# A change to a kernel

A Trainium2 kernel in raw Bass. Each change is traced through the code before it is run; then its result is given, and at the end why.

## The inputs

From the reference program:

~~~python
D_MODEL = 1024
BATCH = 1
SEQ = 256
DEPTH = 2
D_MIX = D_MODEL
CONV_CH = D_MIX // 2
SGU_CH = D_MIX - CONV_CH
CONV_GROUPS = 8
SGU_HEADS = 4
SGU_HEAD_DIM = SGU_CH // SGU_HEADS
CONV_WIDTH = 31
CHUNK = 128
D_IN = 2 * CONV_CH + 2 * SGU_CH
D_FF = 2816
N_EXPERTS = 8
TOP_K = 2
N_DENSE = (DEPTH + 1) // 2
N_MOE = DEPTH // 2
EPS = 1e-6
DEPTH_2 = 1
N_META = 16
BLOCK = 128
PAD = BLOCK - N_META
HEAD_DIM = 64
SB_HEADS = 8
SB_WIDTH = SB_HEADS * HEAD_DIM
SWA_Q_HEADS = 16
SWA_KV_HEADS = 2
SWA_GROUP = SWA_Q_HEADS // SWA_KV_HEADS
SWA_WIDTH = SWA_Q_HEADS * HEAD_DIM
SWA_KV_WIDTH = SWA_KV_HEADS * HEAD_DIM
WINDOW = 128
ROPE_THETA = 10000.0
RMS_EPS = 1e-6
SPLITS = (SB_WIDTH, SB_WIDTH, SB_WIDTH, SWA_WIDTH, SWA_KV_WIDTH, SWA_KV_WIDTH, SB_WIDTH, SWA_WIDTH, D_MODEL, D_MODEL)
IN_COLS = sum(SPLITS)
_drawn_inputs = setup_inputs
def setup_inputs(seed=0):
    out = dict(first_inputs(seed))
    for name, value in second_inputs(seed + 1).items():
        if name != "x":
            out[name + "_2"] = value
    return out
def setup_inputs(seed=0):
    import zlib
    import numpy as np
    out = dict(_drawn_inputs(seed))
    spreads = {}
    factors = {'conv_nb': 3.478,
     'sgu_nb': 3.863,
     'norm_gain_2': 7.977,
     'attn_sinks_2': 8.0,
     'final_norm_gain_2': 2.707}
    for name, (base, spread) in spreads.items():
        noise = np.random.default_rng([zlib.crc32(name.encode()), seed]).standard_normal(out[name].shape)
        drawn = base * np.exp(spread * noise) if base else spread * noise
        out[name] = __import__('jax').numpy.asarray(drawn.astype(out[name].dtype))
    for name, factor in factors.items():
        out[name] = (out[name] * factor).astype(out[name].dtype)
    return out
~~~

## The kernel

This version passes the check below. Parts that the changes do not touch are left out, as marked.

~~~python
import numpy as np
import concourse.bass as bass
from concourse import mybir
F32 = mybir.dt.float32
F32R = mybir.dt.float32r
BF16 = mybir.dt.bfloat16
I32 = mybir.dt.int32
ALU = mybir.AluOpType
ACT = mybir.ActivationFunctionType
AX = mybir.AxisListType
P = 128
T = 256
NB = T // P
D = 1024
KT = D // P
# ... lines 16 to 20 left out
FF = 2816
FT = FF // P
NE = 8
EPS = 1e-6
ITEMS = NE + (2 * T) // (P + 1)
NEG = -1e30
RAWS, SPLITS = 4, 3
RAWSB = 3
# ... lines 29 to 36 stand in the diff
BCH_IN, BCH_SB, BCH_SW, BCH_OUT = 20, 2, 4, 4
Q2W = 320
META = 16
HD = 64
# ... lines 41 to 44 left out
O_SBQ, O_SBK, O_SBV, O_SWQ = 0, 512, 1024, 1536
# ... lines 46 to 49 left out
def constants():
    i = np.arange(P)
    ident = np.eye(P)
    iota = np.tile(i[None, :], (P, 1))
    small = np.concatenate([ident, iota], 1)
# ... lines 55 to 63 left out
    mix = np.concatenate([causal, centre, mean8.reshape(P, -1), spread8.reshape(P, -1)], 1)
    before = (i[:, None] < i[None, :]).astype(float)
    e = np.arange(NE)
    earlier = np.tile((e[None, :] < e[:, None]).astype(float).reshape(1, -1), (P, 1))
    route = np.concatenate([before, np.ones((P, P)), earlier, np.tile(e[None, :], (P, 1))], 1)
# ... lines 69 to 74 left out
    half = HD // 2
    inv = np.float32(10000.0) ** (-np.arange(half, dtype=np.float32) / half)
    def angles(pos):
        a = pos.astype(np.float32)[:, None] * inv.astype(np.float32)[None, :]
        c, s = np.cos(a), np.sin(a)
        return np.concatenate([c, c], 1), np.concatenate([-s, s], 1)
    parts = [upto, -np.ones((P, P)), sbmask, np.concatenate([meta, own], 1), np.concatenate([prev, own], 1)]
# ... lines 82 to 89 stand in the diff
    def nbytes(shape, dt):
        return (int(np.prod(shape[1:])) * size[dt] + 31) // 32 * 32
    def place(name, shape, dt, cursor=None):
        cur = at if cursor is None else cursor
        t = nc.alloc_sbuf_tensor_at(name, list(shape), dt, offset=cur[0])
        cur[0] += nbytes(shape, dt)
        return t
    ring_at = at[0]
    raw = place("raw", [P, RAWS, SLOT], F32)
    high = place("high", [P, SPLITS, SLOT], F32R)
    low = place("low", [P, SPLITS, SLOT], F32R)
# ... lines 101 to 107 left out
    xT_hi = place("xT_hi", [P, KT, T], F32R)
    xT_lo = place("xT_lo", [P, KT, T], F32R)
    gain = place("gain", [P, D], F32)
    small = place("small", [P, 2 * P], F32)
    ident, iota = small[:, 0:P], small[:, P:2 * P]
    eps = place("eps", [P, 1], F32)
# ... lines 114 to 122 stand in the diff
    assert R0 + 56320 <= nc.sbuf_usable_end, (R0, nc.sbuf_usable_end)
    xn = nc.alloc_sbuf_tensor_at("xn", [P, NB, D], F32, offset=R0)
    cur = [R0 + 8192]
# ... lines 126 to 151 left out
    cur = [R0]
# ... lines 153 to 156 left out
    cur = [R0]
    eT_hi = place("eT_hi", [P, FT, P], F32R, cur)
    eT_lo = place("eT_lo", [P, FT, P], F32R, cur)
    eh = place("eh", [P, FF], F32, cur)
# ... lines 161 to 170 stand in the diff
    earlier = croute[:, 2 * P:2 * P + NE * NE].rearrange("p (a b) -> p a b", a=NE)
    number = croute[:, 2 * P + NE * NE:]
    router = place("router", [P, KT, NE], F32, cur)
    router_hi = place("router_hi", [P, KT, NE], F32R, cur)
    router_lo = place("router_lo", [P, KT, NE], F32R, cur)
    assert cur[0] <= nc.sbuf_usable_end
    cur = [R0 + 22528]
# ... lines 178 to 181 left out
    chosen = place("chosen", [P, NB, NE], F32, cur)
    top = place("top", [P, NB], F32, cur)
    share = place("share", [P, NB, NE], F32, cur)
    total = place("total", [P, NB], F32, cur)
    place_in = place("place_in", [P, NB, NE], F32, cur)
    crowd = place("crowd", [P, NE], F32, cur)
    crowds = place("crowds", [P, NE, NE], F32, cur)
# ... lines 189 to 195 stand in the diff
    mT_lo = place("mT_lo", [P, KT, P], F32R, spare)
# ... lines 197 to 200 left out
    cur = [R0]
# ... lines 202 to 221 left out
    cur = [work]
# ... lines 223 to 237 left out
    cur = [gates_at]
# ... lines 239 to 243 left out
    ps = nc.alloc_psum_tensor("ps", [P, 8, 512], F32)
    TP = (4, 5)
    DOWN = (6, 7, 0, 1)
    def f(t):
        return t.bitcast(F32)
    def sem(name):
        return nc.alloc_semaphore(name)
    w_landed = [sem(f"w_landed{s}") for s in range(RAWS)]
    hi_made, lo_made, w_used = sem("hi_made"), sem("lo_made"), sem("w_used")
    wb_landed = [sem(f"wb_landed{s}") for s in range(RAWSB)]
# ... lines 254 to 260 stand in the diff
    sumsq_made = [sem(f"sumsq_made{b}") for b in range(NB)]
# ... lines 262 to 281 left out
    router_hi_made, router_lo_made = sem("router_hi_made"), sem("router_lo_made")
# ... lines 283 to 300 stand in the diff
    def mixer_source(l, j):
        if j < 8:
            q, kh = Z_ORDER[j // 2], j % 2
# ... lines 304 to 313 left out
    wg_v = a["moe_wg"].rearrange("l e (t p) n -> (l e) p t n", p=P)
    wu_v = a["moe_wu"].rearrange("l e (t p) n -> (l e) p t n", p=P)
# ... lines 316 to 325 stand in the diff
    def slot_view(ring, s, rows, width, kt=None):
        return ring[:, s, 0:rows * width].rearrange("p (t n) -> p t n", t=rows)
    def load(sp, c, src):
        if c >= RAWS:
            sp.wait_ge(lo_made, c - RAWS + 1)
        rows, width = src.shape[1], src.shape[2]
        sp.dma_start(slot_view(raw, c % RAWS, rows, width), src).then_inc(w_landed[c % RAWS], 16)
    def load_item(sp, i, j, src):
        sp.wait_ge(lo_made, chunk(i, j - RAWS + 1))
        rows, width = src.shape[1], src.shape[2]
        sp.dma_start(slot_view(raw, j % RAWS, rows, width), src).then_inc(w_landed[j % RAWS], 16)
# ... lines 337 to 360 left out
    def three(out, xh, xl, wh, wl, first, last):
        nc.tensor.matmul(out, xh, wh, start=first, stop=False)
        nc.tensor.matmul(out, xh, wl, start=False, stop=False)
        return nc.tensor.matmul(out, xl, wh, start=False, stop=last)
    def row_product(hT, lT, tiles, s, acc_of, blocks, first, last, rings=None, done=None):
        hr, lr = rings or (high, low)
        wh, wl = (slot_view(r, s, len(tiles), D) for r in (hr, lr))
# ... lines 368 to 380 left out
        for n, t in enumerate(tiles):
            for b in range(blocks):
# ... lines 383 to 393 stand in the diff
    xm_landed, meta_sum, meta_std, meta_made = sem("xm_landed"), sem("meta_sum"), sem("meta_std"), sem("meta_made")
# ... lines 395 to 414 left out
    META_TILES = {1: (192, 320, 0), 2: (0, 320, 128), 3: (0, 320, 448), 4: (0, 256, 768), 8: (0, 256, 1024)}
    META_ORDER = sorted(META_TILES)
    SBO, SWO = O_SBQ, O_SWQ
# ... lines 418 to 433 left out
    def second_loads(sp, n_items):
# ... lines 435 to 438 left out
        for c in range(BCH_IN + BCH_SB + BCH_SW + BCH_OUT):
            if c >= RAWSB:
                sp.wait_ge(blo_made, c - RAWSB + 1)
# ... lines 442 to 448 left out
            sp.dma_start(slot_view(rawb, c % RAWSB, src.shape[1], src.shape[2]), src).then_inc(wb_landed[c % RAWSB], 16)
        for b in range(NB):
            sp.wait_ge(xn_made, 2 * NORMS - 1 + b)
# ... lines 452 to 460 stand in the diff
        pool.wait_ge(second_landed, 32)
        pool.tensor_copy(sbm[:, :], csec[:, 2 * P:3 * P]).then_inc(masks_made, 1)
        pool.tensor_copy(swm[:, :, :], csec[:, 3 * P:7 * P].rearrange("p (b n) -> p b n", b=NB)).then_inc(masks_made, 1)
        pool.tensor_copy(identb[:, :], ident).then_inc(masks_made, 1)
    def second_scalar(act, n_items, prepare, norm_std, xt_high):
        steps = [0]
        def step(ins):
            steps[0] += 1
            ins.then_inc(act_steps, 1)
            act.wait_ge(act_steps, steps[0])
        made = [0]
        def high_upto(c):
            while made[0] <= min(c, 29):
                c1 = made[0]
                act.wait_ge(wb_landed[c1 % RAWSB], 16 * (c1 // RAWSB + 1))
                if c1 >= SPLITS:
                    act.wait_ge(bw_used, c1 - SPLITS + 1)
                n = words_b(c1)
# ... lines 479 to 485 stand in the diff
        nc.scalar.activation(xm_junk[:, :], xm[:, :], ACT.Square, accum_out=meta_s[:, 0:1]).then_inc(meta_sum, 1)
        act.wait_ge(meta_sum, 1)
        nc.scalar.activation(meta_s[:, 1:2], meta_s[:, 0:1], ACT.Sqrt, bias=eps[0:META, 0:1], scale=1.0 / D).then_inc(meta_std, 1)
# ... lines 489 to 494 left out
        nc.scalar.activation(mT_hi[:, :, 0:META], ps[:, 2, 0:KT * META].rearrange("p (t n) -> p t n", t=KT),
                             ACT.Copy).then_inc(mt_hi_made, 1)
# ... lines 497 to 614 left out
    def second_vector(dve, n_items, step, norm_sum, norm_apply, xt_low):
        made = [0]
        def low_upto(c):
            while made[0] <= min(c, 29):
                c1 = made[0]
                dve.wait_ge(bhi_made, c1 + 1)
                n = words_b(c1)
# ... lines 622 to 628 stand in the diff
        dve.wait_ge(meta_std, 1)
        dve.wait_ge(gain_b_landed, 16)
        step(nc.vector.reciprocal(meta_s[:, 2:3], meta_s[:, 1:2]))
        nc.vector.scalar_tensor_tensor(xm[:, :], xm[:, :], meta_s[:, 2:3], gain_b[0:META, :], ALU.mult, ALU.mult).then_inc(meta_made, 1)
# ... lines 633 to 642 left out
        for q in range(9):
            low_upto(q + 2)
            if q in META_TILES:
                lo, hi, to = META_TILES[q]
# ... lines 647 to 651 left out
        half = HD // 2
# ... lines 653 to 1021 left out
    with nc.Block() as block:
        @block.sync
        def _(sp):
            for b in range(NB):
                sp.dma_start(x[:, b, :], a["x"][0, b * P:b * P + P, :]).then_inc(x_landed[b], 16)
            sp.dma_start(gain[:, :], a["norm_mix"][0:1, :].to_broadcast([P, D])).then_inc(gain_landed[0], 16)
            sp.dma_start(small[:, :], a["c_small"]).then_inc(small_landed, 16)
            c = 0
            for l in range(2):
                for j in range(MIX_CHUNKS):
                    load(sp, c, mixer_source(l, j))
                    c += 1
                if l == 0:
# ... lines 1035 to 1045 stand in the diff
            with sp.Fori(NE, ITEMS) as i:
# ... lines 1047 to 1052 stand in the diff
        def _(pool):
            def load_gain(n, src):
                pool.wait_ge(xn_made, 2 * n)
                pool.dma_start(gain[:, :], src.to_broadcast([P, D])).then_inc(gain_landed[1], 16)
            def load_mix(l):
                rows = rows16[:, :]
                pool.dma_start(cmix[:, :], a["c_mix"]).then_inc(mix_landed, 16)
# ... lines 1060 to 1091 left out
            pool.wait_ge(mix_landed, 16 * 18)
            diagonals(1)
# ... lines 1094 to 1099 stand in the diff
        def _(act):
            made = [0]
# ... lines 1102 to 1217 left out
            for b in range(NB):
                nc.scalar.activation(xn_hi[:, b, :], xn[:, b, :], ACT.Copy).then_inc(xs_hi, 1)
# ... lines 1220 to 1276 stand in the diff
            made = [0]
# ... lines 1278 to 1282 left out
            def step(ins):
                steps[0] += 1
                ins.then_inc(dve_steps, 1)
                dve.wait_ge(dve_steps, steps[0])
# ... lines 1287 to 1323 left out
            def mixer(l):
# ... lines 1325 to 1341 left out
                def conv(first_tap, last_tap):
                    for k in range(first_tap, last_tap):
                        for n, t in enumerate(DVE_TILES, base + len(DVE_TILES) * k):
# ... lines 1345 to 1349 left out
                            else:
                                dve.wait_ge(conv_step, n - len(DVE_TILES) + 1)
                                ins = nc.vector.scalar_tensor_tensor(yT[:, t, :], src, w, yT[:, t, :], ALU.mult, ALU.add)
# ... lines 1353 to 1371 left out
                for b in range(NB):
                    dve.wait_ge(sp_filled, 2 * l + b + 1)
                    dve.wait_ge(u_made, 2 * l + b + 1)
                    for hh in range(SH):
                        part = u[:, b, hh * P:hh * P + P]
                        ins = nc.vector.scalar_tensor_tensor(part, ps[:, b, hh * P:hh * P + P], cols[:, hh:hh + 1], part,
# ... lines 1378 to 1393 left out
                for m in range(2):
                    dve.wait_ge(rb_filled, 2 * l + m + 1)
                    dve.wait_ge(yc_made, 2 * l + m + 1)
                    nc.vector.tensor_tensor(yT[:, 2 * m:2 * m + 2, :], yT[:, 2 * m:2 * m + 2, :],
                                            ps[:, 3 - m, :].rearrange("p (t n) -> p t n", t=2), ALU.mult).then_inc(yn_made, 1)
                for m in range(2):
                    dve.wait_ge(cat_hi, 4 * l + 3 + m)
                    nc.vector.tensor_tensor(xT_lo[:, 2 * m:2 * m + 2, :], sq[:, 2 * m:2 * m + 2, :],
# ... lines 1402 to 1407 stand in the diff
                dve.wait_ge(x_landed[b], 16)
                norm_apply(0, xn, b)
# ... lines 1410 to 1415 left out
            for j in range(FFN_CHUNKS):
                low_upto(c0 + min(j + 2, FFN_CHUNKS + 1))
                if j < 16 and j % 2 == 1:
                    q = j // 2
                    for b in range(NB):
                        dve.wait_ge(w_used, MIX_CHUNKS + 2 * q + 2)
                        dve.wait_ge(silu_made, 2 * q + b + 1)
                        part = h[:, b, (q % 4) * TW:(q % 4) * TW + TW]
# ... lines 1424 to 1450 left out
            nc.vector.tensor_scalar(chosen[:, :, :], rank[:, :, :], 1.5, None, ALU.is_lt).then_inc(chosen_made, 1)
# ... lines 1452 to 1456 left out
            step(nc.vector.tensor_tensor(share[:, :, :], share[:, :, :],
                                         total[:, :].rearrange("p (b o) -> p b o", o=1).to_broadcast([P, NB, NE]), ALU.mult))
            dve.wait_ge(places_ready, 1)
            step(nc.vector.scalar_tensor_tensor(place_in[:, :, :], ps[:, 1, 0:NB * NE].rearrange("p (b e) -> p b e", b=NB), 1.0,
# ... lines 1461 to 1554 stand in the diff
                item(i, low_item)
            dve.wait_ge(routed, 1)
            n_items = dve.value_load(plan[0:1, 3:4], min_val=NE - 1, max_val=ITEMS - 1) + 1
# ... lines 1558 to 1567 stand in the diff
            def norm_transposes(n, tn, b):
# ... lines 1569 to 1706 left out
            for d in range(8):
                c = c0 + 16 + d
                pe.wait_ge(lo_made, c + 1)
                tiles = down_tiles(d)
# ... lines 1711 to 1728 left out
            nc.tensor.matmul(ps[:, 1, NE:2 * NE], before, chosen[:, 1, :], start=True, stop=False)
            nc.tensor.matmul(ps[:, 1, NE:2 * NE], ones, chosen[:, 0, :], start=False, stop=True)
            nc.tensor.matmul(ps[:, 1, 2 * NE:3 * NE], ones, chosen[:, 0, :], start=True, stop=False)
# ... lines 1732 to 1804 stand in the diff
            pe.wait_ge(routed, 1)
            n_items = pe.value_load(plan[0:1, 3:4], min_val=NE - 1, max_val=ITEMS - 1) + 1
# ... lines 1807 to 1815 stand in the diff
        "meta_tokens_2", "norm_gain_2", "w_in_2", "w_branch_sb_2", "w_branch_swa_2", "w_out_2", "attn_sinks_2",
# ... lines 1817 to 1831 left out
~~~

## The check

Each version is built for the chip and then run in the instruction-level simulator with its race detector on. The run must end, and the outputs must be finite and agree with the reference within bounds. A version can fail by a data race, a semaphore race, a deadlock, NaN or inf, wrong values, a read of memory that it has not written, or a refusal by the build. The simulator fills memory that was never written with NaN and refuses most reads of bytes that still belong to an earlier tile.

## Change 1, to the kernel above

~~~diff
--- before.py
+++ after.py
@@ -29,8 +29,10 @@
 SLOT = 3072
 MIX_CHUNKS = 12
 FFN_CHUNKS = 24
-GW = 704
 TW = 352
+HALF = FF // 2
+HT = FT // 2
+PIECES = ((0, 512), (512, 1024), (1024, HALF))
 LAYER_CHUNKS = MIX_CHUNKS + FFN_CHUNKS
 MOE0 = LAYER_CHUNKS + MIX_CHUNKS
 SLOTB = 2560
@@ -82,8 +84,9 @@
     for pos in (META + i, META + P + i, i):
         parts += angles(pos)
     second = np.concatenate(parts, 1)
+    zero = np.zeros((1, D))
     return {k: np.ascontiguousarray(v, dtype=np.float32) for k, v in
-            dict(c_small=small, c_mix=mix, c_route=route, c_second=second).items()}
+            dict(c_small=small, c_mix=mix, c_route=route, c_second=second, c_zero=zero).items()}
 def model_program(nc, a, out):
     at = [((nc.sbuf_base + 63) // 64) * 64]
     size = {F32: 4, F32R: 4, I32: 4, BF16: 2}
@@ -114,9 +117,10 @@
     sumsq = place("sumsq", [P, NB], F32)
     std = place("std", [P, NB], F32)
     rstd = place("rstd", [P, NB], F32)
-    items = place("items", [P, ITEMS + 1, 4], F32)
-    now = place("now", [P, 2], F32)
-    gates_now = place("gates_now", [P, 2], F32)
+    row_of = place("row_of", [P, 2, NB], F32)
+    row_idx = place("row_idx", [P, 2, NB], I32)
+    row_gate = place("row_gate", [P, 2, NB], F32)
+    turn = place("turn", [P, 2], F32)
     unused = place("unused", [P, 24], F32)
     plan = place("plan", [P, 4], I32)
     R0 = at[0]
@@ -161,10 +165,19 @@
     xn_hi = place("xn_hi", [P, NB, D], F32R, cur)
     xn_lo = place("xn_lo", [P, NB, D], F32R, cur)
     pick = place("pick", [P, NB, P], F32R, cur)
-    drop = place("drop", [P, NB, P], F32R, cur)
     assert cur[0] <= nc.sbuf_usable_end, cur
-    xe_hi, eo_hi = (xT_hi[:, 4 * n:4 * n + 4, :].rearrange("p a b -> p (a b)") for n in range(2))
-    xe_lo, eo_lo = (xT_lo[:, 4 * n:4 * n + 4, :].rearrange("p a b -> p (a b)") for n in range(2))
+    xe_hi = xT_hi[:, 0:4, :].rearrange("p a b -> p (a b)")
+    xe_lo = xT_lo[:, 0:4, :].rearrange("p a b -> p (a b)")
+    cur = [R0 + 33792]
+    second_at = [cur[0]]
+    xg = place("xg", [P, D], F32, cur)
+    eo = place("eo", [P, D], F32, cur)
+    y_first = place("y_first", [P, NB, D], F32, cur)
+    y_second = place("y_second", [P, NB, D], F32, second_at)
+    assert cur[0] <= nc.sbuf_usable_end, cur
+    xs = nc.dram_tensor("xs", ((ITEMS + 1) * P, D), F32, kind="Internal").ap()
+    ys = nc.dram_tensor("ys", (ITEMS * P, D), F32, kind="Internal").ap()
+    xs_v, ys_v = (t.rearrange("(i p) n -> i p n", p=P) for t in (xs, ys))
     cur = [nc.sbuf_usable_end // 32 * 32 - 2112]
     croute = place("croute", [P, 2 * P + NE * NE + NE], F32, cur)
     before, ones = croute[:, 0:P], croute[:, P:2 * P]
@@ -189,7 +202,11 @@
     crowd_at = place("crowd_at", [P, NE], F32, cur)
     which = place("which", [P, 3, NE], F32, cur)
     planf = place("planf", [P, 4], F32, cur)
-    dots = place("dots", [P, 3, 5, NE], F32, cur)
+    dots = place("dots", [P, 3, NE], F32, cur)
+    over = place("over", [P, NB, NE], F32, cur)
+    shift = place("shift", [P, NE], F32, cur)
+    dest = place("dest", [P, NB, NE], F32, cur)
+    same = place("same", [P, NB, NE], F32, cur)
     assert cur[0] <= R0 + 22528 + 11264, cur
     meta_kv = place("meta_kv", [P, 1280], F32, spare)
     mT_hi = place("mT_hi", [P, KT, P], F32R, spare)
@@ -254,7 +271,7 @@
     bhi_made, blo_made, bw_used = sem("bhi_made"), sem("blo_made"), sem("bw_used")
     x_landed = [sem(f"x_landed{b}") for b in range(NB)]
     gain_landed = [sem("gain0_landed"), sem("gain_landed")]
-    region_free = sem("region_free")
+    region_free, pool_steps = sem("region_free"), sem("pool_steps")
     small_landed, gain_b_landed = sem("small_landed"), sem("gain_b_landed")
     mix_landed, route_landed, second_landed = sem("mix_landed"), sem("route_landed"), sem("second_landed")
     eps_made = sem("eps_made")
@@ -283,18 +300,26 @@
     logits_ready, logit_made, expo_made = sem("logits_ready"), sem("logit_made"), sem("expo_made")
     chosen_made, places_ready, routed = sem("chosen_made"), sem("places_ready"), sem("routed")
     xs_hi, xs_lo = sem("xs_hi"), sem("xs_lo")
-    now_made, pick_made = sem("now_made"), sem("pick_made")
+    pick_made, rows_made = sem("pick_made"), sem("rows_made")
+    g0_filled, g0_hi, g0_freed = sem("g0_filled"), sem("g0_hi"), sem("g0_freed")
+    xs_zero, ys_zero, xs_landed, xg_landed = sem("xs_zero"), sem("ys_zero"), sem("xs_landed"), sem("xg_landed")
+    eo_made, eo_landed, y_landed, moe_added = sem("eo_made"), sem("eo_landed"), sem("y_landed"), sem("moe_added")
     tp_filled, tp_hi, tp_freed = sem("tp_filled"), sem("tp_hi"), sem("tp_freed")
     esilu_made, emult_made = sem("esilu_made"), sem("emult_made")
-    eo_hi_made, eo_lo_made = sem("eo_hi_made"), sem("eo_lo_made")
     Z_ORDER = (1, 0, 3, 2)
     DVE_TILES = (0, 1, 3)
     PE_TILE = 2
     OUT_ROWS = (4, 6, 0, 2)
     def down_tiles(d):
         return range(3 * d, min(3 * d + 3, FT))
+    def half_tiles(d):
+        first = HT * (d // 4) + 3 * (d % 4)
+        return range(first, min(first + 3, HT * (d // 4 + 1)))
     def words(c):
-        j = (c - MOE0) % FFN_CHUNKS if c >= MOE0 else c % LAYER_CHUNKS - MIX_CHUNKS
+        if c >= MOE0:
+            j = (c - MOE0) % FFN_CHUNKS
+            return 2 * HALF if j < 16 else D * len(half_tiles(j - 16))
+        j = c % LAYER_CHUNKS - MIX_CHUNKS
         if j < 0:
             return 2048
         return 8 * TW if j < 16 else D * len(down_tiles(j - 16))
@@ -316,10 +341,11 @@
     wd_v = a["moe_wd"].rearrange("l e (t p) n -> (l e) p t n", p=P)
     def expert_source(e, j):
         if j < 16:
-            g, kh = j // 4, j % 2
-            w = wg_v if j % 4 < 2 else wu_v
-            return w[e, :, 4 * kh:4 * kh + 4, g * GW:g * GW + GW]
-        t = down_tiles(j - 16)
+            g, k = j // 4, 2 * (j % 4)
+            w = wg_v if g % 2 == 0 else wu_v
+            first = HALF * (g // 2)
+            return w[e, :, k:k + 2, first:first + HALF]
+        t = half_tiles(j - 16)
         return wd_v[e, :, t[0]:t[-1] + 1, :]
     def chunk(i, j):
         return MOE0 + FFN_CHUNKS * i + j
@@ -383,11 +409,12 @@
                 mm = products(n, t, b)
         return mm
     BATCHES = ((0, 4), (4, 8), (8, 11), (11, 15), (15, 19), (19, 22))
-    BATCH_GROUPS = (1, 2, 2, 3, 4, 4)
-    GATHER_AFTER = {19: (0, 1), 21: (2, 3)}
-    AFTER_T = {6: 0, 9: 1, 10: 2, 13: 3, 17: 4, 18: 5}
+    BATCH_BANKS = (6, 7, 6, 0, 1, 0)
+    FILLS = 8
+    X_AFTER = {20: (0, 1), 21: (1, 0)}
+    AFTER_T = {9: 0, 10: 1, 11: 2, 17: 3, 18: 4, 19: 5}
     def fill_no(i, pos):
-        return 16 * i + pos
+        return FILLS * i + pos
     def batch_of(tile):
         return next(n for n, (lo, hi) in enumerate(BATCHES) if lo <= tile < hi)
     NORMS = 7
@@ -452,9 +479,9 @@
             sp.dma_start(out[0, b * P:b * P + P, :], xn[:, b, :]).then_inc(out_written, 16)
         sp.wait_ge(out_written, 32)
     def second_small_loads(pool):
-        pool.wait_ge(region_free, 1)
         pool.memset(f(mT_hi[:, :, :]), 0.0).then_inc(mt_zero, 1)
         pool.memset(f(mT_lo[:, :, :]), 0.0).then_inc(mt_zero, 1)
+        pool.wait_ge(region_free, 1)
         pool.memset(sbkTm[:, :, :, :], 0.0).then_inc(mt_zero, 1)
         pool.dma_start(csec[:, :], a["c_second"]).then_inc(second_landed, 16)
         pool.dma_start(sinks[:, :], a["attn_sinks_2"][0:1, :].to_broadcast([P, SWH])).then_inc(second_landed, 16)
@@ -479,7 +506,7 @@
                 nc.scalar.activation(highb[:, c1 % SPLITS, 0:n], rawb[:, c1 % RAWSB, 0:n], ACT.Copy).then_inc(bhi_made, 1)
                 made[0] += 1
         prepare(ACT.Sqrt)
-        act.wait_ge(tp_freed, fill_no(n_items, 4))
+        act.wait_ge(moe_added, 3)
         norm_std(4, 0)
         norm_std(4, 1)
         act.wait_ge(xm_landed, 16)
@@ -622,7 +649,7 @@
                 nc.vector.tensor_tensor(lowb[:, c1 % SPLITS, 0:n], rawb[:, c1 % RAWSB, 0:n], f(highb[:, c1 % SPLITS, 0:n]),
                                         ALU.subtract).then_inc(blo_made, 1)
                 made[0] += 1
-        dve.wait_ge(tp_freed, fill_no(n_items, 4))
+        dve.wait_ge(moe_added, 4)
         norm_sum(4)
         norm_apply(4, x, 0)
         norm_apply(4, x, 1)
@@ -1035,11 +1062,27 @@
                     for j in range(FFN_CHUNKS):
                         load(sp, c, ffn_source(j))
                         c += 1
+                        if 4 <= j < 16:
+                            zero = a["c_zero"][0:1, :].to_broadcast([P, D])
+                            sp.dma_start(xs_v[j - 4, :, :], zero).then_inc(xs_zero, 16)
+                            if j < 15:
+                                sp.dma_start(ys_v[j - 4, :, :], zero).then_inc(ys_zero, 16)
+            def load_tokens(i):
+                if isinstance(i, int):
+                    sp.wait_ge(xs_landed, 16 * 2 * NB)
+                    sp.wait_ge(g0_filled, 4)
+                else:
+                    sp.wait_ge(tp_filled, fill_no(i, 0))
+                sp.dma_start(xg[:, :], xs_v[i + 1, :, :]).then_inc(xg_landed, 16)
             for j in range(FFN_CHUNKS):
+                if j == 12:
+                    load_tokens(0)
                 load(sp, c, expert_source(0, j))
                 c += 1
             with sp.Fori(1, NE) as i:
                 for j in range(FFN_CHUNKS):
+                    if j == 12:
+                        load_tokens(i)
                     load_item(sp, i, j, expert_source(i, j))
             sp.wait_ge(routed, 1)
             n_items = sp.value_load(plan[0:1, 3:4], min_val=NE - 1, max_val=ITEMS - 1) + 1
@@ -1047,6 +1090,8 @@
                 with sp.If(i < n_items):
                     e = sp.value_load(plan[0:1, bass.ds(i - NE, 1)], min_val=0, max_val=NE - 1)
                     for j in range(FFN_CHUNKS):
+                        if j == 12:
+                            load_tokens(i)
                         load_item(sp, i, j, expert_source(e, j))
             second_loads(sp, n_items)
         @block.gpsimd
@@ -1094,6 +1139,26 @@
             sgu_gain(1)
             load_gain(3, a["norm_ffn"][1:2, :])
             load_gain(4, a["norm_final"].rearrange("(o d) -> o d", o=1))
+            pool.wait_ge(rows_made, 1)
+            pool.wait_ge(xs_zero, 16 * (ITEMS + 1))
+            for r in range(2):
+                for b in range(NB):
+                    pool.indirect_dma_start(xs, bass.IndirectOffsetOnAxis(row_idx[:, r, b:b + 1], 0), xn[:, b, :],
+                                            None).then_inc(xs_landed, 16)
+            pool.wait_ge(routed, 1)
+            n_items = pool.value_load(plan[0:1, 3:4], min_val=NE - 1, max_val=ITEMS - 1) + 1
+            for r, y in enumerate((y_first, y_second)):
+                pool.wait_ge(eo_landed, 16 * (n_items + r))
+                if r == 0:
+                    pool.wait_ge(g0_filled, 4)
+                else:
+                    pool.wait_ge(tp_filled, fill_no(n_items, 0))
+                    pool.wait_ge(y_landed, 16 * NB)
+                pool.tensor_tensor(turn[:, r:r + 1], eps[:, :], eps[:, :], ALU.add).then_inc(pool_steps, 1)
+                pool.wait_ge(pool_steps, r + 1)
+                for b in range(NB):
+                    pool.indirect_dma_start(y[:, b, :], None, ys,
+                                            bass.IndirectOffsetOnAxis(row_idx[:, r, b:b + 1], 0)).then_inc(y_landed, 16)
             second_small_loads(pool)
             load_gain(5, a["final_norm_gain_2"].rearrange("(o d) -> o d", o=1))
         @block.scalar
@@ -1220,57 +1285,64 @@
             prepare(ACT.Exp)
             act.wait_ge(logit_made, 1)
             nc.scalar.activation(share[:, :, :], share[:, :, :], ACT.Exp).then_inc(expo_made, 1)
-            def gathered_high(fill, p):
-                act.wait_ge(tp_filled, fill + 1)
-                nc.scalar.activation(xe_hi[:, p * 2 * P:(p + 1) * 2 * P], ps[:, TP[p % 2], 0:2 * P], ACT.Copy).then_inc(tp_hi, 1)
-            def item(i, mh, finish):
+            def item(i, mh):
                 first = isinstance(i, int)
                 if not first:
                     mh(i, 0)
                     mh(i, 1)
-                if not first:
                     finish(i)
                 mh(i, 2)
                 for j in range(3, FFN_CHUNKS + 2):
                     if j < FFN_CHUNKS:
                         mh(i, j)
                     c = j - 2
-                    if c < 16 and c % 4 == 1:
-                        g = c // 4
+                    if c in (3, 11):
+                        half = c // 8
                         act.wait_ge(w_used, chunk(i, c) + 1)
-                        if first and g == 0:
+                        if first and half == 0:
                             act.wait_ge(routed, 1)
-                        for t in range(2):
-                            nc.scalar.activation(eh[:, g * GW + t * TW:g * GW + t * TW + TW], ps[:, t, 0:TW],
+                        for t, (lo, hi) in enumerate(PIECES):
+                            nc.scalar.activation(eh[:, half * HALF + lo:half * HALF + hi], ps[:, t, 0:hi - lo],
                                                  ACT.Silu).then_inc(esilu_made, 1)
                     if c in AFTER_T:
                         n = AFTER_T[c]
                         lo, hi = BATCHES[n]
-                        act.wait_ge(tp_filled, fill_no(i, 6 + n) + 1)
+                        act.wait_ge(tp_filled, fill_no(i, n) + 1)
+                        if first and n == 0:
+                            act.wait_ge(xs_landed, 16 * 2 * NB)
                         nc.scalar.activation(eT_hi[:, lo:hi, :].rearrange("p t n -> p (t n)"),
-                                             ps[:, TP[n % 2], 0:(hi - lo) * P], ACT.Copy).then_inc(tp_hi, 1)
-                    for p in GATHER_AFTER.get(c, ()):
-                        gathered_high(fill_no(i, 12 + p), p)
-            def finish(i):
+                                             ps[:, BATCH_BANKS[n], 0:(hi - lo) * P], ACT.Copy).then_inc(tp_hi, 1)
+                    if c in X_AFTER:
+                        part, bank = X_AFTER[c]
+                        act.wait_ge(tp_filled, fill_no(i, 6 + part) + 1)
+                        nc.scalar.activation(xe_hi[:, part * 4 * P:(part + 1) * 4 * P], ps[:, bank, :], ACT.Copy).then_inc(tp_hi, 1)
+            def finish(i, last=False):
                 act.wait_ge(w_used, chunk(i, 0))
+                act.wait_ge(eo_landed, 16 * i)
+                if last:
+                    act.wait_ge(y_landed, 16 * NB)
                 for half in range(2):
-                    nc.scalar.activation(eo_hi[:, half * 512:half * 512 + 512], ps[:, 6 + half, :], ACT.Copy).then_inc(eo_hi_made, 1)
+                    nc.scalar.activation(eo[:, half * 512:half * 512 + 512], ps[:, 6 + half, :], ACT.Copy).then_inc(eo_made, 1)
+                act.wait_ge(eo_made, 2 * i)
+                act.dma_start(ys_v[i - 1, :, :], eo[:, :]).then_inc(eo_landed, 16)
             def static_high(i, j):
                 if chunk(0, j) >= made[0]:
                     high_upto(chunk(0, j))
             def high_item(i, j):
                 make_high_item(act, i, j)
+            act.wait_ge(ys_zero, 16 * ITEMS)
             for p in range(4):
-                gathered_high(p, p)
-            item(0, static_high, finish)
+                act.wait_ge(g0_filled, p + 1)
+                nc.scalar.activation(xe_hi[:, p * 2 * P:(p + 1) * 2 * P], ps[:, TP[p % 2], 0:2 * P], ACT.Copy).then_inc(g0_hi, 1)
+            item(0, static_high)
             with act.Fori(1, NE) as i:
-                item(i, high_item, finish)
+                item(i, high_item)
             act.wait_ge(routed, 1)
             n_items = act.value_load(plan[0:1, 3:4], min_val=NE - 1, max_val=ITEMS - 1) + 1
             with act.Fori(NE, ITEMS) as i:
                 with act.If(i < n_items):
-                    item(i, high_item, finish)
-            finish(n_items)
+                    item(i, high_item)
+            finish(n_items, last=True)
             second_scalar(act, n_items, prepare, norm_std, xt_high)
         @block.vector
         def _(dve):
@@ -1402,6 +1474,7 @@
                                             f(xT_hi[:, 2 * m:2 * m + 2, :]), ALU.subtract).then_inc(cat_lo, 1)
                 low_upto(c0 + MIX_CHUNKS)
             nc.vector.memset(eps[:, :], EPS).then_inc(eps_made, 1)
+            nc.vector.memset(row_of[:, :, :], 0.0).then_inc(eo_landed, 16)
             dve.wait_ge(x_landed[1], 16)
             norm_sum(0)
             for b in range(NB):
@@ -1461,94 +1534,75 @@
                                                 chosen[:, :, :], ALU.add, ALU.mult))
             step(nc.vector.tensor_scalar(place_in[:, :, :], place_in[:, :, :], -1.0, None, ALU.add))
             step(nc.vector.tensor_scalar(crowd[:, :], ps[:, 1, NB * NE:(NB + 1) * NE], P + 0.5, None, ALU.is_gt))
-            for b in range(NB):
-                step(nc.vector.tensor_copy(items[:, 0:NE, b], place_in[:, b, :]))
-                step(nc.vector.tensor_copy(items[:, 0:NE, 2 + b], share[:, b, :]))
-            def add_scattered(pos, half):
-                for b in range(NB):
-                    part = x[:, b, half * 512:half * 512 + 512]
-                    dve.wait_ge(tp_filled, pos + b + 1)
-                    nc.vector.scalar_tensor_tensor(part, ps[:, TP[b], :], gates_now[:, b:b + 1], part, ALU.mult,
-                                                   ALU.add).then_inc(tp_freed, 1)
-            def finish(i):
-                for half in range(2):
-                    dve.wait_ge(eo_hi_made, 2 * i + half - 1)
-                    nc.vector.tensor_tensor(eo_lo[:, half * 512:half * 512 + 512], ps[:, 6 + half, :],
-                                            f(eo_hi[:, half * 512:half * 512 + 512]), ALU.subtract).then_inc(eo_lo_made, 1)
-            def select(i):
-                row = items[:, i:i + 1, :] if isinstance(i, int) else items[:, bass.ds(i, 1), :]
-                nc.vector.tensor_copy(now[:, :], row[:, 0, 0:2]).then_inc(now_made, 1)
-                dve.wait_ge(now_made, 2 * i + 1)
-                for b in range(NB):
-                    nc.vector.tensor_scalar(pick[:, b, :], iota, now[:, b:b + 1], None, ALU.is_equal).then_inc(pick_made, 1)
-            def gathered_low(i, p):
-                dve.wait_ge(tp_hi, 10 * i + p + 1)
-                nc.vector.tensor_copy(xe_lo[:, p * 2 * P:(p + 1) * 2 * P], ps[:, TP[p % 2], 2 * P:4 * P]).then_inc(tp_freed, 1)
             def item(i, ml):
                 first = isinstance(i, int)
-                row = items[:, i:i + 1, :] if first else items[:, bass.ds(i, 1), :]
                 ml(i, 0)
                 ml(i, 1)
-                if not first:
-                    finish(i)
                 ml(i, 2)
                 for j in range(3, FFN_CHUNKS + 2):
                     if j < FFN_CHUNKS:
                         ml(i, j)
                     c = j - 2
-                    if c < 16 and c % 4 == 3:
-                        g = c // 4
+                    if c in (7, 15):
+                        half = c // 8
                         dve.wait_ge(w_used, chunk(i, c) + 1)
-                        for t in range(2):
-                            dve.wait_ge(esilu_made, 8 * i + 2 * g + t + 1)
-                            part = eh[:, g * GW + t * TW:g * GW + t * TW + TW]
-                            nc.vector.tensor_tensor(part, part, ps[:, 2 + t, 0:TW], ALU.mult).then_inc(emult_made, 1)
-                    if c == 3 and not first:
-                        add_scattered(fill_no(i, 0), 0)
-                    if c == 4 and not first:
-                        add_scattered(fill_no(i, 2), 1)
-                    if c == 4:
-                        if not first:
-                            dve.wait_ge(tp_freed, fill_no(i, 3) + 1)
-                        nc.vector.tensor_copy(gates_now[:, :], row[:, 0, 2:4]).then_inc(now_made, 1)
-                        dve.wait_ge(now_made, 2 * i + 2)
-                    if c == 5:
-                        for b in range(NB):
-                            dve.wait_ge(tp_filled, fill_no(i, 4 + b) + 1)
-                            nc.vector.tensor_copy(drop[:, b, :], ps[:, TP[b], 0:P]).then_inc(tp_freed, 1)
+                        for t, (lo, hi) in enumerate(PIECES):
+                            dve.wait_ge(esilu_made, 6 * i + 3 * half + t + 1)
+                            part = eh[:, half * HALF + lo:half * HALF + hi]
+                            nc.vector.tensor_tensor(part, part, ps[:, 3 + t, 0:hi - lo], ALU.mult).then_inc(emult_made, 1)
                     if c in AFTER_T:
                         n = AFTER_T[c]
                         lo, hi = BATCHES[n]
-                        dve.wait_ge(tp_hi, 10 * i + 4 + n + 1)
-                        nc.vector.tensor_tensor(eT_lo[:, lo:hi, :].rearrange("p t n -> p (t n)"), ps[:, TP[n % 2], 0:(hi - lo) * P],
+                        dve.wait_ge(tp_hi, fill_no(i, n) + 1)
+                        nc.vector.tensor_tensor(eT_lo[:, lo:hi, :].rearrange("p t n -> p (t n)"),
+                                                ps[:, BATCH_BANKS[n], 0:(hi - lo) * P],
                                                 f(eT_hi[:, lo:hi, :]).rearrange("p t n -> p (t n)"),
                                                 ALU.subtract).then_inc(tp_freed, 1)
-                    if c == 16:
-                        select(i + 1)
-                    for p in GATHER_AFTER.get(c, ()):
-                        gathered_low(i + 1, p)
+                    if c in X_AFTER:
+                        part, bank = X_AFTER[c]
+                        dve.wait_ge(tp_hi, fill_no(i, 6 + part) + 1)
+                        words = slice(part * 4 * P, (part + 1) * 4 * P)
+                        nc.vector.tensor_tensor(xe_lo[:, words], ps[:, bank, :], f(xe_hi[:, words]), ALU.subtract).then_inc(tp_freed, 1)
             def static_low(i, j):
                 if chunk(0, j) >= made[0]:
                     low_upto(chunk(0, j))
             def low_item(i, j):
                 make_low_item(dve, i, j)
-            select(0)
+            for b in range(NB):
+                nc.vector.tensor_scalar(pick[:, b, :], iota, place_in[:, b, 0:1], None, ALU.is_equal).then_inc(pick_made, 1)
             for p in range(4):
-                gathered_low(0, p)
+                dve.wait_ge(g0_hi, p + 1)
+                nc.vector.tensor_copy(xe_lo[:, p * 2 * P:(p + 1) * 2 * P], ps[:, TP[p % 2], 2 * P:4 * P]).then_inc(g0_freed, 1)
+            def experts(row):
+                return row.rearrange("p (o e) -> p o e", o=1).to_broadcast([P, NB, NE])
+            def tokens(column):
+                return column.rearrange("p (b o) -> p b o", o=1).to_broadcast([P, NB, NE])
             step(nc.vector.tensor_tensor(crowds[:, :, :], crowd[:, :].rearrange("p (o e) -> p o e", o=1).to_broadcast([P, NE, NE]),
                                          earlier, ALU.mult))
             step(nc.vector.tensor_reduce(crowd_at[:, :], crowds[:, :, :], AX.X, ALU.add))
+            step(nc.vector.tensor_tensor(shift[:, :], crowd_at[:, :], number, ALU.subtract))
+            step(nc.vector.tensor_scalar(shift[:, :], shift[:, :], float(P), float(P * (NE - 1)), ALU.mult, ALU.add))
+            step(nc.vector.tensor_scalar(over[:, :, :], place_in[:, :, :], P - 0.5, None, ALU.is_gt))
+            step(nc.vector.tensor_tensor(dest[:, :, :], over[:, :, :], experts(shift[:, :]), ALU.mult))
+            step(nc.vector.tensor_tensor(dest[:, :, :], dest[:, :, :], place_in[:, :, :], ALU.add))
+            step(nc.vector.tensor_scalar(shift[:, :], number, float(P), 1.0, ALU.mult, ALU.add))
+            step(nc.vector.tensor_tensor(dest[:, :, :], dest[:, :, :], experts(shift[:, :]), ALU.add))
+            step(nc.vector.tensor_tensor(dest[:, :, :], dest[:, :, :], chosen[:, :, :], ALU.mult))
+            step(nc.vector.tensor_reduce(row_of[:, 1, :], dest[:, :, :], AX.X, ALU.max))
+            step(nc.vector.tensor_reduce(row_of[:, 0, :], dest[:, :, :], AX.X, ALU.add))
+            step(nc.vector.tensor_tensor(row_of[:, 0, :], row_of[:, 0, :], row_of[:, 1, :], ALU.subtract))
+            for r in range(2):
+                step(nc.vector.tensor_tensor(same[:, :, :], dest[:, :, :], tokens(row_of[:, r, :]), ALU.is_equal))
+                step(nc.vector.tensor_tensor(same[:, :, :], same[:, :, :], share[:, :, :], ALU.mult))
+                step(nc.vector.tensor_reduce(row_gate[:, r, :], same[:, :, :], AX.X, ALU.add))
+            step(nc.vector.tensor_scalar(row_of[:, :, :], row_of[:, :, :], -1.0, None, ALU.add))
+            nc.vector.tensor_copy(row_idx[:, :, :], row_of[:, :, :]).then_inc(rows_made, 1)
             for k in range(ITEMS - NE):
                 step(nc.vector.scalar_tensor_tensor(which[:, k, :], crowd_at[:, :], float(k), crowd[:, :], ALU.is_equal, ALU.mult))
-                for n, row in enumerate((place_in[:, 0, :], place_in[:, 1, :], share[:, 0, :], share[:, 1, :])):
-                    step(nc.vector.tensor_tensor_reduce(out=dots[:, k, n, :], in0=which[:, k, :], in1=row, scale=1.0, scalar=0.0,
-                                                        op0=ALU.mult, op1=ALU.add, accum_out=items[:, NE + k, n:n + 1]))
-                step(nc.vector.tensor_tensor_reduce(out=dots[:, k, 4, :], in0=which[:, k, :], in1=number, scale=1.0, scalar=0.0,
+                step(nc.vector.tensor_tensor_reduce(out=dots[:, k, :], in0=which[:, k, :], in1=number, scale=1.0, scalar=0.0,
                                                     op0=ALU.mult, op1=ALU.add, accum_out=planf[:, k:k + 1]))
-            step(nc.vector.tensor_scalar(items[:, NE:ITEMS, 0:NB], items[:, NE:ITEMS, 0:NB], -float(P), None, ALU.add))
             step(nc.vector.tensor_reduce(planf[:, 3:4], crowd[:, :], AX.X, ALU.add))
             step(nc.vector.tensor_scalar(planf[:, 3:4], planf[:, 3:4], float(NE - 1), None, ALU.add))
-            step(nc.vector.memset(items[:, ITEMS, :], -1.0))
             nc.vector.tensor_copy(plan[:, :], planf[:, :]).then_inc(routed, 1)
             item(0, static_low)
             with dve.Fori(1, NE) as i:
@@ -1558,10 +1612,13 @@
             with dve.Fori(NE, ITEMS) as i:
                 with dve.If(i < n_items):
                     item(i, low_item)
-            finish(n_items)
+            for r, y in enumerate((y_first, y_second)):
+                for b in range(NB):
+                    dve.wait_ge(y_landed, 16 * (NB * r + b + 1))
+                    nc.vector.scalar_tensor_tensor(x[:, b, :], y[:, b, :], row_gate[:, r, b:b + 1], x[:, b, :], ALU.mult,
+                                                   ALU.add).then_inc(moe_added, 1)
+                dve.wait_ge(moe_added, NB * (r + 1))
             nc.vector.memset(one[:, :], 1.0).then_inc(region_free, 1)
-            add_scattered(fill_no(n_items, 0), 0)
-            add_scattered(fill_no(n_items, 2), 1)
             second_vector(dve, n_items, step, norm_sum, norm_apply, xt_low)
         @block.tensor
         def _(pe):
@@ -1732,73 +1789,72 @@
             nc.tensor.matmul(ps[:, 1, 2 * NE:3 * NE], ones, chosen[:, 1, :], start=False, stop=True).then_inc(places_ready, 1)
             keep_warm(3, 36)
             pe.wait_ge(xs_lo, 2)
-            def scatter(first_fill, half):
-                c = slice(half * 512, half * 512 + 512)
-                for b in range(NB):
-                    pe.wait_ge(tp_freed, first_fill + b - 1)
-                    nc.tensor.matmul(ps[:, TP[b], :], drop[:, b, :], eo_hi[:, c], start=True, stop=False)
-                    nc.tensor.matmul(ps[:, TP[b], :], drop[:, b, :], eo_lo[:, c], start=False, stop=True).then_inc(tp_filled, 1)
-            def gather(fill, p):
-                if not isinstance(fill, int) or fill >= 2:
-                    pe.wait_ge(tp_freed, fill - 1)
+            def gather(p):
+                if p >= 2:
+                    pe.wait_ge(g0_freed, p - 1)
                 for part, base in ((xn_hi, 0), (xn_lo, 2 * P)):
                     for kk in range(2):
                         k = 2 * p + kk
                         for b in range(NB):
                             mm = nc.tensor.matmul(ps[:, TP[p % 2], base + kk * P:base + kk * P + P],
                                                   part[:, b, k * P:k * P + P], pick[:, b, :], start=(b == 0), stop=(b == 1))
+                mm.then_inc(g0_filled, 1)
+            def token_tiles(i, part, bank):
+                pe.wait_ge(xg_landed, 16 * (i + 1))
+                pe.wait_ge(tp_freed, fill_no(i, 5 + part))
+                for kk in range(4):
+                    k = 4 * part + kk
+                    mm = nc.tensor.transpose(ps[:, bank, kk * P:kk * P + P], xg[:, k * P:k * P + P], ident)
                 mm.then_inc(tp_filled, 1)
             def item(i):
                 first = isinstance(i, int)
                 for j in range(16):
-                    g, up, kh = j // 4, j % 4 // 2, j % 2
+                    g, up, half = j // 4, j // 4 % 2, j // 8
                     pe.wait_ge(lo_made, chunk(i, j) + 1)
                     if j == 0:
-                        pe.wait_ge(tp_freed, 4 if first else fill_no(i, 0))
-                    if kh == 0 and not (first and g == 0):
-                        pe.wait_ge(emult_made if up else esilu_made, 8 * i + 2 * g)
-                    wh, wl = (slot_view(r, j % SPLITS, 4, GW) for r in (high, low))
-                    for k in range(4):
-                        kt = 4 * kh + k
-                        for t in range(2):
-                            c = slice(t * TW, t * TW + TW)
-                            mm = three(ps[:, 2 * up + t, 0:TW], xe_hi[:, kt * P:kt * P + P], xe_lo[:, kt * P:kt * P + P],
-                                       wh[:, k, c], wl[:, k, c], kt == 0, kt == KT - 1)
+                        if first:
+                            pe.wait_ge(g0_freed, 4)
+                        else:
+                            pe.wait_ge(tp_freed, fill_no(i, 0))
+                    if j == 4 and not first:
+                        pe.wait_ge(emult_made, 6 * i)
+                    if j == 8:
+                        pe.wait_ge(esilu_made, 6 * i + 3)
+                    if j == 12:
+                        pe.wait_ge(emult_made, 6 * i + 3)
+                    wh, wl = (slot_view(r, j % SPLITS, 2, HALF) for r in (high, low))
+                    for k in range(2):
+                        kt = 2 * (j % 4) + k
+                        for t, (lo, hi) in enumerate(PIECES):
+                            mm = three(ps[:, 3 * up + t, 0:hi - lo], xe_hi[:, kt * P:kt * P + P], xe_lo[:, kt * P:kt * P + P],
+                                       wh[:, k, lo:hi], wl[:, k, lo:hi], kt == 0, kt == KT - 1)
                     mm.then_inc(w_used, 1)
-                    if j == 3 and not first:
-                        pe.wait_ge(eo_lo_made, 2 * i)
-                        scatter(fill_no(i, 0), 0)
-                    if j == 4 and not first:
-                        scatter(fill_no(i, 2), 1)
-                    if j == 5:
-                        for b in range(NB):
-                            pe.wait_ge(tp_freed, fill_no(i, 4 + b) - 1)
-                            nc.tensor.transpose(ps[:, TP[b], 0:P], f(pick[:, b, :]), ident).then_inc(tp_filled, 1)
                     hidden_transposes(i, j)
                 for d in range(8):
                     j = 16 + d
-                    tiles = down_tiles(d)
+                    tiles = half_tiles(d)
                     pe.wait_ge(lo_made, chunk(i, j) + 1)
-                    pe.wait_ge(tp_freed, fill_no(i, 6 + batch_of(tiles[-1])) + 1)
+                    pe.wait_ge(tp_freed, fill_no(i, max(batch_of(tiles[-1]), 2)) + 1)
                     row_product(eT_hi, eT_lo, tiles, j % SPLITS, lambda b, half: 6 + half, 1, d == 0,
                                 d == 7).then_inc(w_used, 1)
                     hidden_transposes(i, j)
-                    if j in GATHER_AFTER:
-                        pe.wait_ge(pick_made, 2 * i + 4)
-                        for p in GATHER_AFTER[j]:
-                            gather(fill_no(i, 12 + p), p)
+                    if j in X_AFTER:
+                        token_tiles(i, *X_AFTER[j])
             def hidden_transposes(i, j):
                 if j in AFTER_T:
                     n = AFTER_T[j]
                     lo, hi = BATCHES[n]
-                    pe.wait_ge(emult_made, 8 * i + 2 * BATCH_GROUPS[n])
-                    pe.wait_ge(tp_freed, fill_no(i, 6 + n) - 1)
+                    pe.wait_ge(emult_made, 6 * i + n + 1)
+                    if n < 2 and not isinstance(i, int):
+                        pe.wait_ge(eo_made, 2 * i)
+                    if n in (2, 5):
+                        pe.wait_ge(tp_freed, fill_no(i, n) - 1)
                     for t in range(lo, hi):
-                        mm = nc.tensor.transpose(ps[:, TP[n % 2], (t - lo) * P:(t - lo + 1) * P], eh[:, t * P:t * P + P], ident)
+                        mm = nc.tensor.transpose(ps[:, BATCH_BANKS[n], (t - lo) * P:(t - lo + 1) * P], eh[:, t * P:t * P + P], ident)
                     mm.then_inc(tp_filled, 1)
             pe.wait_ge(pick_made, 2)
             for p in range(4):
-                gather(p, p)
+                gather(p)
             item(0)
             with pe.Fori(1, NE) as i:
                 item(i)
@@ -1807,9 +1863,6 @@
             with pe.Fori(NE, ITEMS) as i:
                 with pe.If(i < n_items):
                     item(i)
-            pe.wait_ge(eo_lo_made, 2 * n_items)
-            scatter(fill_no(n_items, 0), 0)
-            scatter(fill_no(n_items, 2), 1)
             second_tensor(pe, n_items, norm_transposes)
 _INS = ["x", "norm_mix", "w_in", "conv_w", "conv_b", "conv_ng", "conv_nb", "sgu_ng", "sgu_nb", "sgu_w", "sgu_b", "w_out",
         "norm_ffn", "ffn_wg", "ffn_wu", "ffn_wd", "moe_router", "moe_wg", "moe_wu", "moe_wd", "norm_final",
~~~

### Trace

1. Hunks in order.
- Constants: `HALF`=1408, `HT`=11 and `PIECES` replace `GW`; new input `c_zero`.
- SBUF: `items`, `now`, `gates_now`, `drop` go. `row_of`, `row_idx`, `row_gate`, `turn`, `over`, `shift`, `dest`, `same` come. `xg`, `eo`, `y_first`, `y_second` overlay `xn_hi`/`xn_lo`. DRAM gains `xs` (12×128 rows) and `ys` (11×128 rows).
- Semaphores: `pool_steps`, `g0_*`, `xs_*`, `ys_zero`, `xg_landed`, `eo_made`, `eo_landed`, `y_landed`, `moe_added`, `rows_made`.
- Chunks: `half_tiles`, `words`, `expert_source`; `BATCH_BANKS`=(6,7,6,0,1,0), `FILLS`=8, `X_AFTER`, new `AFTER_T`.
- Second layer: two memsets move above the `region_free` wait; two waits become `moe_added`.
- SP: zero fills and `load_tokens`. Pool: four scatters, four gathers. ACT: `finish` stores `eo`. DVE: row arithmetic, final adds. PE: new banks and `token_tiles`.

2. Counts. `ITEMS` = 8 + 512//129 = 11. The fills at j=4..15 give 12 `xs` blocks and 11 `ys` blocks. Pool waits 16·12 on `xs_zero` and ACT waits 16·11 on `ys_zero`; both are full totals, so completion order among the fills does not matter.

3. Chunk sizes. Gate/up chunks use 2·1408 = 2816 words and down chunks at most 3072, within `SLOT`. `half_tiles(3)` is 9,10; `half_tiles(4)` is 11..13; `half_tiles(7)` is 20,21. All 22 tiles are covered once.

4. Row arithmetic. A chosen token at place p of expert e gets p+128e+1. With p≥128 the shift 128(crowd_at−e)+896 makes it 128·crowd_at+1024+(p−128)+1, the overflow item's row. Unchosen entries become 0 through `chosen`. Max, and sum minus max, split the two rows; after −1 they lie in 0..1407. `row_gate` is formed before the −1, so its equality matches. Each intermediate goes through `step`, which waits on DVE completion.

5. Does the scatter read a live `xn`? ACT writes `eT_hi`, which overlaps `xn`, first at n=0 of item 0, after `act.wait_ge(xs_landed, 16 * 2 * NB)` = 64, the total of the four scatters. `eT_lo` starts at R0+11264, past `xn`'s 8192 bytes. Closed.

6. Overlays. `xg`/`eo` cover `xn_hi` (33792..41984) and `y_first` covers `xn_lo` (41984..50176). The first `xg` load waits `g0_filled` 4, PE's last gather. `y_first` has the same wait. `y_second` replaces `xg`/`eo` after `eo_landed` 16(n+1) and `tp_filled` 8n, so the last store and last transposes are past. The extent is far under R0+56320.

7. Is the `memset(row_of)` increment of 16 on `eo_landed` a miscount? It seeds the count: `finish(1)` waits 16, then its store brings 32; `finish(2)` waits 32. One store is in flight at a time, so each threshold has one completion. At the end it is 16(n+1), as Pool expects for r=1.

8. `load_tokens`. For i=1 it waits `tp_filled` 8, i.e. item 0's six batches and two token tiles; PE's `token_tiles(0)` waited `xg_landed` 16 first. So loads of `xg` are serial. SP waits at j=12 of item i for PE's fills of item i−1, whose chunks are already issued; no cycle appears.

9. PSUM in an item.
- Gate uses banks 0..2 and up uses 3..5. At j=8 the wait is `esilu_made` 6i+3, at j=12 `emult_made` 6i+3, and at j=4 `emult_made` 6i.
- n=0 and n=1 use banks 6 and 7 after `eo_made` 2i. n=2 reuses bank 6 after `tp_freed` 8i+1. Down products in 6,7 start after `tp_freed` 8i+3.
- n=3 in bank 0 waits `emult_made` 6i+4, which follows the silu of that piece; n=4 in bank 1 waits 6i+5; n=5 waits `tp_freed` 8i+4.
- Token part 0 in bank 1 waits 8i+5 (n=4 freed); part 1 in bank 0 waits 8i+6. The next item's j=0 waits 8(i+1).
No bank is shared without a wait.

10. Progress. At c=9 ACT waits for n=0; PE needs `emult_made` 6i+1, from DVE at c=7, from ACT at c=3. d=5 (tiles 14..16) needs batch 4, freed at c=18; d=6 needs batch 5, freed at c=19. `finish(i)` needs only chunk (i,−1)'s products. No loop is found.

11. Legality. Pool's `turn` add is in SBUF; PSUM is read only by ACT and DVE. The store is issued by ACT and the indirect DMAs by Pool, as the DMA page of the Trainium skill assigns them.

12. Final gathers. For each r Pool issues two DMAs back to back, both `.then_inc(y_landed, 16)`, with no wait between b=0 and b=1. DVE consumes with `dve.wait_ge(y_landed, 16 * (NB * r + b + 1))`: thresholds 16, 32, 48, 64. Is 16 tied to the b=0 gather? Both are in flight on one semaphore. The Trainium skill (DMA: Bandwidth & Descriptors) states that each engine posts its own +1, that two DMAs in flight sharing a semaphore can fill each other's count, and that DMAs on one queue are not ordered in completion. Eight increments of b=0 and eight of b=1 meet 16 while part of `y_first[:, 0, :]` is still being written. At r=1 the start value is 32 and 48 is exposed likewise. Pool's own wait for 32 comes only before r=1; nothing separates the pair. The other new shared counts (`xs_landed`, `xs_zero`, `ys_zero`) are waited only at totals. The finding stands.

13. Moved memsets of `mT_hi`/`mT_lo` precede `region_free` now. They lie in `spare`, whose base is left out, so no overlap can be stated.

14. Weighing. Routing, banks and overlays hold; the one printed fault is the intermediate wait on `y_landed`, where increments from either gather can meet 16 or 48. It shows as a semaphore race, with the read of `y` as its consequence. The reservation is that a simulator which orders one queue's completions would let it through. The forecast is a semaphore race.

Verdict before the run: it fails with a semaphore race (chance of passing: 36 in 100).

### Result

The version failed with a semaphore race.

~~~text
SemaphoreRace: DVE (I-3620) waits for semaphore $197 y_landed >= 16, which can be met by Pool (I-941) (incremented it to 16) and also by Pool (I-944) (incremented it to 32): on hardware the wait may pass after either.
~~~

## Why change 1 failed

Another version passed the same check. Against the failing version:

~~~diff
--- before.py
+++ after.py
@@ -303,7 +303,8 @@
     pick_made, rows_made = sem("pick_made"), sem("rows_made")
     g0_filled, g0_hi, g0_freed = sem("g0_filled"), sem("g0_hi"), sem("g0_freed")
     xs_zero, ys_zero, xs_landed, xg_landed = sem("xs_zero"), sem("ys_zero"), sem("xs_landed"), sem("xg_landed")
-    eo_made, eo_landed, y_landed, moe_added = sem("eo_made"), sem("eo_landed"), sem("y_landed"), sem("moe_added")
+    eo_made, eo_landed, moe_added = sem("eo_made"), sem("eo_landed"), sem("moe_added")
+    y_landed = [[sem(f"y_landed{r}{b}") for b in range(NB)] for r in range(2)]
     tp_filled, tp_hi, tp_freed = sem("tp_filled"), sem("tp_hi"), sem("tp_freed")
     esilu_made, emult_made = sem("esilu_made"), sem("emult_made")
     Z_ORDER = (1, 0, 3, 2)
@@ -1153,12 +1154,11 @@
                     pool.wait_ge(g0_filled, 4)
                 else:
                     pool.wait_ge(tp_filled, fill_no(n_items, 0))
-                    pool.wait_ge(y_landed, 16 * NB)
                 pool.tensor_tensor(turn[:, r:r + 1], eps[:, :], eps[:, :], ALU.add).then_inc(pool_steps, 1)
                 pool.wait_ge(pool_steps, r + 1)
                 for b in range(NB):
                     pool.indirect_dma_start(y[:, b, :], None, ys,
-                                            bass.IndirectOffsetOnAxis(row_idx[:, r, b:b + 1], 0)).then_inc(y_landed, 16)
+                                            bass.IndirectOffsetOnAxis(row_idx[:, r, b:b + 1], 0)).then_inc(y_landed[r][b], 16)
             second_small_loads(pool)
             load_gain(5, a["final_norm_gain_2"].rearrange("(o d) -> o d", o=1))
         @block.scalar
@@ -1320,7 +1320,8 @@
                 act.wait_ge(w_used, chunk(i, 0))
                 act.wait_ge(eo_landed, 16 * i)
                 if last:
-                    act.wait_ge(y_landed, 16 * NB)
+                    for b in range(NB):
+                        act.wait_ge(y_landed[0][b], 16)
                 for half in range(2):
                     nc.scalar.activation(eo[:, half * 512:half * 512 + 512], ps[:, 6 + half, :], ACT.Copy).then_inc(eo_made, 1)
                 act.wait_ge(eo_made, 2 * i)
@@ -1614,7 +1615,7 @@
                     item(i, low_item)
             for r, y in enumerate((y_first, y_second)):
                 for b in range(NB):
-                    dve.wait_ge(y_landed, 16 * (NB * r + b + 1))
+                    dve.wait_ge(y_landed[r][b], 16)
                     nc.vector.scalar_tensor_tensor(x[:, b, :], y[:, b, :], row_gate[:, r, b:b + 1], x[:, b, :], ALU.mult,
                                                    ALU.add).then_inc(moe_added, 1)
                 dve.wait_ge(moe_added, NB * (r + 1))
~~~

Pool issues the two gathers of one `r` back to back, `for b in range(NB): pool.indirect_dma_start(y[:, b, :], ...).then_inc(y_landed, 16)`, with no wait between them. DVE then waits `dve.wait_ge(y_landed, 16 * (NB * r + b + 1))`: 16, 32, 48, 64. Both gathers of `r` = 0 are in flight on one count. The message names the pair: I-941 brings `y_landed` to 16, I-944 to 32, and I-3620's wait for 16 can be met after either. The wait for 48 has the same form, starting from 32; that one was not run to a report. 32 is the total of the gathers of `r` = 0, and those of `r` = 1 are issued only after Pool's own wait for it; 64 is the total of all four.

The deciding rule comes from the DMA page of the Trainium skill, and the message agrees: a wait below the total of DMAs that are issued on a shared semaphore with no wait between them does not say which DMA landed.

The repair makes `y_landed[r][b]`, one semaphore per gather; Pool increments that one and DVE waits for 16 on it. That cures the fault. Pool's dropped wait for `16 * NB` is no longer needed to separate the counts.

A chip would be harmed too: the page says the engines' increments mix across such DMAs, so DVE could read part of `y_first[:, 0, :]` before it landed and add stale values to `x`.

The trace in hindsight. The forecast was right and by the real cause. Step 12 decided it: it quoted the shared increment and the thresholds 16, 32, 48, 64 and singled out 16 and 48, as the message confirms for 16. One step is false. Step 10 says "`finish(i)` needs only chunk (i,−1)'s products"; `finish` also has `act.wait_ge(eo_landed, 16 * i)` and, for the last, `act.wait_ge(y_landed, 16 * NB)`. Those are met by the seed, earlier stores and the gathers of `r` = 0, so the conclusion of no cycle stands. The reservation in step 14 about one queue's completions is settled by the message. Step 13 rested on left-out lines; the passing version keeps those memsets, so the check raises no objection there.

To carry over. When a change issues several DMAs on one semaphore with no wait between them, check that every wait on it counts all increments except those ordered after the wait or after the increments that it counts; a wait for a part of the increments in flight together does not identify a DMA.
